# A change to a kernel

A Trainium2 kernel in raw Bass. Each change is traced through the code before it is run; then its result is given, and at the end why.

## The inputs

From the reference program:

~~~python
D_MODEL = 1024
BATCH = 1
SEQ = 512
DEPTH = 2
CHUNK = 64
ROPE_THETA = 10000.0
EPS = 1e-6
NEG = -1e30
N_BRANCH = 3
A_HEADS = 8
A_KV_HEADS = 2
A_HEAD_DIM = 64
A_WINDOW = 128
A_WIN_CHUNKS = A_WINDOW // CHUNK
A_WIDTH = A_HEADS * A_HEAD_DIM
A_KV_WIDTH = A_KV_HEADS * A_HEAD_DIM
B_HEADS = 4
B_KEY_DIM = 64
B_VAL_DIM = 128
B_GATE_RANK = 16
B_GATE_TAU = 16.0
B_KW = B_HEADS * B_KEY_DIM
B_WIDTH = B_HEADS * B_VAL_DIM
C_HEADS = 8
C_Q_RANK = 256
C_KV_RANK = 128
C_NOPE = 64
C_ROPE = 32
C_V = 64
C_WIDTH = C_HEADS * C_V
Q_BLOCK = 128
IN_SIZES = (
    A_WIDTH, A_KV_WIDTH, A_KV_WIDTH, A_WIDTH,
    B_KW, B_KW, B_WIDTH, B_GATE_RANK, B_WIDTH,
    C_Q_RANK, C_KV_RANK, C_ROPE, C_WIDTH,
    N_BRANCH * D_MODEL,
)
IN_WIDTH = sum(IN_SIZES)
kernel_name = "hybrid_swa_gla_mla_gated_merge"
_drawn_inputs = setup_inputs
def setup_inputs(seed: int = 0) -> dict:
    key = jax.random.key(seed)
    ks = jax.random.split(key, 18)
    f32 = jnp.float32
    def nrm(k, shape, scale):
        return jax.random.normal(k, shape, f32) * scale
    return {
        "x": nrm(ks[0], (BATCH, SEQ, D_MODEL), 1.0),
        "norm_g": 1.0 + nrm(ks[1], (DEPTH, D_MODEL), 0.02),
        "w_in": nrm(ks[2], (DEPTH, D_MODEL, IN_WIDTH), D_MODEL ** -0.5),
        "a_sinks": nrm(ks[3], (DEPTH, A_HEADS), 0.5),
        "w_oa": nrm(ks[4], (DEPTH, A_WIDTH, D_MODEL), A_WIDTH ** -0.5),
        "w_alpha": nrm(ks[5], (DEPTH, B_GATE_RANK, B_KW), B_GATE_RANK ** -0.5),
        "b_alpha": nrm(ks[6], (DEPTH, B_KW), 0.1),
        "b_head_g": 1.0 + nrm(ks[7], (DEPTH, B_VAL_DIM), 0.02),
        "w_ob": nrm(ks[8], (DEPTH, B_WIDTH, D_MODEL), B_WIDTH ** -0.5),
        "cq_g": 1.0 + nrm(ks[9], (DEPTH, C_Q_RANK), 0.02),
        "w_uq": nrm(ks[10], (DEPTH, C_Q_RANK, C_HEADS * (C_NOPE + C_ROPE)), C_Q_RANK ** -0.5),
        "ckv_g": 1.0 + nrm(ks[11], (DEPTH, C_KV_RANK), 0.02),
        "w_ukv": nrm(ks[12], (DEPTH, C_KV_RANK, C_HEADS * (C_NOPE + C_V)), C_KV_RANK ** -0.5),
        "w_oc": nrm(ks[13], (DEPTH, C_WIDTH, D_MODEL), C_WIDTH ** -0.5),
        "w_out": nrm(ks[14], (DEPTH, D_MODEL, D_MODEL), D_MODEL ** -0.5),
        "final_g": 1.0 + nrm(ks[15], (D_MODEL,), 0.02),
    }
def setup_inputs(seed=0):
    import zlib
    import numpy as np
    out = dict(_drawn_inputs(seed))
    spreads = {}
    factors = {'norm_g': 2.807,
     'a_sinks': 64.0,
     'b_alpha': 2.679,
     'b_head_g': 6.168,
     'cq_g': 8.0,
     'ckv_g': 8.0,
     'final_g': 8.214}
    for name, (base, spread) in spreads.items():
        noise = np.random.default_rng([zlib.crc32(name.encode()), seed]).standard_normal(out[name].shape)
        drawn = base * np.exp(spread * noise) if base else spread * noise
        out[name] = __import__('jax').numpy.asarray(drawn.astype(out[name].dtype))
    for name, factor in factors.items():
        out[name] = (out[name] * factor).astype(out[name].dtype)
    return out
~~~

## The kernel

This version passes the check below. Parts that the changes do not touch are left out, as marked.

~~~python
from contextlib import ExitStack
import numpy as np
import concourse.bass as bass
from concourse import mybir
F32 = mybir.dt.float32
F32R = mybir.dt.float32r
ALU = mybir.AluOpType
ACT = mybir.ActivationFunctionType
AX_X = mybir.AxisListType.X
DEPTH, D, S, CHUNK, P = 2, 1024, 512, 64, 128
EPS, NEG = 1e-6, -1e30
KT = D // P
TT = S // P
NC = S // CHUNK
A_HEADS, A_KV, A_DH = 8, 2, 64
GROUP = A_HEADS // A_KV
B_HEADS, B_DK, B_DV, B_RANK, B_TAU = 4, 64, 128, 16, 16.0
C_HEADS, C_QR, C_KVR, C_NOPE, C_ROPE, C_V = 8, 256, 128, 64, 32, 64
C_DH = C_NOPE + C_ROPE
A_SCALE, C_SCALE = A_DH ** -0.5, C_DH ** -0.5
BR = 512 // P
PX = 0
PC = [1, 2, 7]
PN1 = [3, 4, 5, 6]
PQA = [8, 9, 14, 15]
PQB = [10, 11]
PN2 = [12, 13, 16, 17]
PG = [18, 34, 53]
PM = [22, 38, 57]
PO = [30, 49, 65]
PUKV, PUQ = 46, 47
PW = 69
PIECES = 77
RAW = HL = 3
LATE = 2
TURN_PARTS, SP_PARTS, ACT_PARTS = 16, 8, 12
WARM = 6
def outputs_of(p):
    if p in PN1 or p in PN2:
        return 0
    if any(o <= p < o + 4 for o in PO):
        return 2
    return {PUKV: 8, PUQ: 3, PUQ + 1: 3}.get(p, 1)
def first_output(p):
    return sum(outputs_of(q) for q in range(p))
def act_reads(p, o):
    return (p == PUKV and o % 2 == 0) or (p, o) == (PUQ, 2) or p == PUQ + 1
def by_act(r):
    return sum(first_output(p) + o < r for p in (PUKV, PUQ, PUQ + 1) for o in range(outputs_of(p)) if act_reads(p, o))
def by_dve(r):
    return r - by_act(r)
def emptied_by(r):
    by_scalar = by_act(r + 1) > by_act(r)
    return not by_scalar, by_scalar
def signals_before(p):
    return sum(max(outputs_of(q), 1) for q in range(p))
def gate_index(p):
    for b in range(3):
        if PG[b] <= p < PG[b] + 4:
            return b, p - PG[b]
        if PM[b] <= p < PM[b] + 8:
            return b, 4 + p - PM[b]
    return None
C_SETS = (((1, 0, 0), (1, 1, 256)), ((0, 0, 0), (2, 0, 128)), ((0, 1, 0), (2, 1, 128)), ((3, 0, 0),), ((3, 1, 0),))
MIXED = (1, 2)
def make_schedule():
    todo = [("begin", 0)]
    def piece(*ps):
        for p in ps:
            for q in range(4):
                todo.append(("quarter", 4 * p + q))
    def half(p, n):
        todo.extend(("quarter", 4 * p + 2 * n + q) for q in range(2))
    def step(*names):
        for name, i in names:
            todo.append((name, i))
# ... lines 77 to 132 left out
    def quarters(n):
        for _ in range(min(n, len(fill))):
            q = fill.pop(0)
            todo.append(("quarter", q))
            g = gate_index(q // 4)
            if q % 4 == 3 and g is not None:
                b, j = g
                todo.append(("tanh", 12 * b + j))
                if 1 <= j < BR:
                    todo.append(("silu", BR * b + j - 1))
                if j == BR - 1:
                    todo.append(("silu", BR * b + j))
    fill = [4 * p + q for p in [*range(PO[0], PO[0] + 4), *range(PG[1], PG[1] + 12)] for q in range(4)]
    def spread(events):
        done = 0
        for at, *steps in events:
            quarters(at - done)
            done = at
            todo.extend(steps)
        quarters(len(fill))
# ... lines 153 to 207 left out
SCHEDULE = make_schedule()
def make_sends():
    ready = [("turn_a", 1), ("turn_a", 3)] + [("turn_c", y) for y in range(len(C_SETS))]
    behind = [("turn_a", 1), ("turn_a", 3), ("turn_c", 0), ("values_a", 0)] + [("value_c", y) for y in range(len(C_SETS) - 2)]
    sends = {}
    for n in range(len(ready)):
        at = max(SCHEDULE.index(ready[n]), SCHEDULE.index(behind[n]))
        quarter = [i for name, i in SCHEDULE[:at] if name == "quarter"][-1] + 1
        sends.setdefault(quarter // 4 + (2 if quarter % 4 < 2 else 3), []).append(n)
    return sends
SENDS = make_sends()
AUX = [s for s in SCHEDULE if s[0] in ("rms", "latent")]
HEAD_ORDER = (0, 2, 1, 3)
G_X, G_BH, G_CQ, G_CKV, SINKS = 0, 8, 9, 11, 12
PARAMS = 20
IDENT, KEEP = 0, 128
K_TABLE = 130
LATER = 130 + 2 * TT * C_ROPE // 2
CONSTS = LATER + P
class Signal:
    def __init__(self, ctx, nc, name, per_layer, before=0):
        self.sem = ctx.enter_context(nc.semaphore(name))
        self.per_layer, self.before = per_layer, before
    def at(self, layer, n):
        assert n > 0 or self.before > 0, "a wait on a register's value needs it above zero"
        return layer * self.per_layer + (self.before + max(n, 1 - self.before))
def build_hybrid_trunk(nc, x_t, pieces, params, alpha, tables, consts, final_g, out, k_rope_dram, ends_dram):
    with ExitStack() as ctx:
        def sb(name, shape, dt=F32):
            return ctx.enter_context(nc.sbuf_tensor(name, shape, dt))
        def sig(name, per_layer, before=0):
            return Signal(ctx, nc, name, per_layer, before)
# ... lines 240 to 245 left out
        gates = sb("gates", [P, 12, S])
# ... lines 247 to 264 left out
        decay = sb("decay", [P, 2 * NC])
# ... lines 266 to 312 left out
        ends = soft
        log_a = gates[:, 10:12, :].rearrange("p a (t n) -> p (a t) n", t=2)
        log_hi, log_lo = (y[:, 0:2, :].rearrange("p a (t n) -> p (a t) n", t=2) for y in (y_hi, y_lo))
        ring = [ctx.enter_context(nc.psum_tensor(f"ring{i}", [P, S], F32)) for i in range(3)]
        quad = ctx.enter_context(nc.psum_tensor("nat", [P, 4, S], F32))
        nat = [quad[:, i, :] for i in range(4)]
        aux = ctx.enter_context(nc.psum_tensor("aux", [P, S], F32))
# ... lines 320 to 323 left out
        def tokens_of(i, tile):
            if i - TT in MIXED:
                g = i - TT - MIXED[0]
                return tile[:, 2 * g:2 * g + 2, :].rearrange("p f (s r n) -> p s f r n", s=2, r=2)[:, :, :, 0, :]
            t = i if i < TT else C_SETS[i - TT if i == TT else n_sets - 1][0][0]
            return tile[:, 0:BR, t * P:(t + 1) * P]
        def pre_of(i):
            return y_pre[:, :].rearrange("p (s f n) -> p s f n", s=2, f=2) if i - TT in MIXED else \
                y_pre[:, :].rearrange("p (f n) -> p f n", f=BR)
# ... lines 333 to 335 left out
        HEADS = ((0, slice(0, 256)), (1, slice(0, 256)), (0, slice(256, 512)), (1, slice(256, 512)))
# ... lines 337 to 339 left out
        lat_sq_hi, lat_sq_lo = sig("lat_sq_hi", 2), sig("lat_sq_lo", 2)
        hi_split, lo_split = sig("hi_split", PIECES), sig("lo_split", PIECES)
        proj_done = sig("proj_done", signals_before(PIECES), HL + 1)
        proj_free = sig("proj_free", by_dve(first_output(PIECES)), KT)
        ring_act = sig("ring_act", by_act(first_output(PIECES)))
        k_ab_set, k_ab_prod, k_ab_rot, ab_turned = sig("k_ab_set", 4), sig("k_ab_prod", 4), sig("k_ab_rot", 2), sig("ab_turned", 4)
        norm_turned, nat_norm = sig("norm_turned", 4), sig("nat_norm", 1)
# ... lines 347 to 349 left out
        ACT_TILES = KT - LATE
        x_sq, x_acc = sig("x_sq", KT, ACT_TILES), sig("x_acc", KT, KT - LATE)
        warm_set = sig("warm_set", 0)
        sum_hi, sum_lo = sig("sum_hi", 1), sig("sum_lo", 1)
# ... lines 354 to 357 left out
        rstd_set = sig("rstd_set", 1)
        ones_row = sig("ones_row", 1)
        rope_scaled = sig("rope_scaled", 2)
        rope_out = sig("rope_out", 10)
        k_rope_saved, k_rope_placed = sig("k_rope_saved", 16), sig("k_rope_placed", 64)
        q_rope_placed = sig("q_rope_placed", 256)
        gla_soft = sig("gla_soft", 3)
        later_set, log_hi_set, log_lo_set = sig("later_set", 0), sig("log_hi_set", 1), sig("log_lo_set", 1)
        gate_in, gate_log, decay_in, dec_set = sig("gate_in", 1), sig("gate_log", 1), sig("decay_in", 1), sig("dec_set", 1)
        ends_set, ends_saved, ends_placed = sig("ends_set", 1), sig("ends_saved", 32), sig("ends_placed", 32)
        k_dec_set, v_a_set, v_b_set = sig("k_dec_set", TT), sig("v_a_set", TT), sig("v_b_set", TT)
        v_cleared, v_shifted = sig("v_cleared", 1), sig("v_shifted", 32)
        lat_sq, lat_acc, lat_rs = sig("lat_sq", 3), sig("lat_acc", 1), sig("lat_rs", 2)
        lat_norm, lat_hi_set, lat_lo_set = sig("lat_norm", 3), sig("lat_hi_set", 3), sig("lat_lo_set", 3)
        state_in, state_set = sig("state_in", 4), sig("state_set", 2 * NC)
        read_done, read_sq, head_sum = sig("read_done", 4), sig("read_sq", 4), sig("head_sum", 4)
        head_std, head_nat, head_blocks = sig("head_std", 1), sig("head_nat", 4), sig("head_blocks", 4)
        y_pre_set, y_hi_set, y_lo_set = sig("y_pre_set", B_HEADS), sig("y_hi_set", 12), sig("y_lo_set", 12)
        gate_tanh, silu_set = sig("gate_tanh", 36), sig("silu_set", 12)
# ... lines 377 to 384 left out
        POOL_PARTS = TURN_PARTS - ACT_PARTS
# ... lines 386 to 397 left out
        HALF = D // 2
# ... lines 399 to 406 left out
        NA = TT * A_KV
        LN_EXP, SQRT = "natural_log_exp_and_others", "sqrt_and_others"
        SETUP = 16 * 4
        block = ctx.enter_context(nc.Block())
        def place_blocks(engine, group, part, placed):
            i, j = divmod(part, 4)
            dst = turned[group if group < 2 else 2 - group % 2]
            engine.dma_start(dst[32 * j:32 * j + 32, S * i:S * i + S],
                             work[32 * i:32 * i + 32, 3 + j, :]).then_inc(placed.sem, 16)
        @block.sync
        def _(sp):
# ... lines 418 to 432 left out
            for n in range(RAW + 1, DEPTH * PIECES):
                layer, p = divmod(n - RAW, PIECES)
                if p in (PQA[1] + 3, PQA[3] + 3):
                    pair = (PQA[1] + 3, PQA[3] + 3).index(p)
                    sp.wait_ge(rope_out.sem, rope_out.at(layer, 6 + 2 * pair))
                    for hh in range(GROUP):
                        for half in range(2):
                            sp.dma_start(q_a[64 * pair + 32 * half:64 * pair + 32 * half + 32, hh, :],
                                         work[32 * hh:32 * hh + 32, 4 + half, :]).then_inc(q_placed.sem, 16)
                elif p == PQB[0] + 3:
                    sp.wait_ge(ends_set.sem, ends_set.at(layer, 1))
                    for c in range(2):
                        sp.dma_start(ends_dram[:, c:c + 1, :].rearrange("t c n -> c t n"),
                                      ends[CHUNK * c + CHUNK - 1:CHUNK * c + CHUNK, :, :]).then_inc(ends_saved.sem, 16)
                elif p == PQB[0] + 5:
                    sp.wait_ge(ends_saved.sem, ends_saved.at(layer, 32))
                    for j in range(2):
                        sp.dma_start(decay[:, NC * j:NC * j + NC], ends_dram[:, :, j * P:(j + 1) * P].rearrange("t c p -> p (t c)"),
                                      allow_slow_non_contiguous=True).then_inc(ends_placed.sem, 16)
                elif p == PUKV + 3:
                    sp.wait_ge(k_rope_saved.sem, k_rope_saved.at(layer, 16))
                    sp.wait_ge(read_done.sem, read_done.at(layer, 4))
                    for a in range(GROUP):
                        sp.dma_start(k_r[32 * a:32 * a + 32, :], k_rope_dram).then_inc(k_rope_placed.sem, 16)
                elif p == PUQ + 4:
                    sp.wait_ge(rope_out.sem, rope_out.at(layer, 10))
                    for g, half, a in ((g, half, a) for g in range(2) for half in range(2) for a in range(GROUP)):
                        sp.dma_start(q_r[32 * a + 16 * half:32 * a + 16 * half + 16, g, :],
# ... lines 461 to 466 left out
                for group in SENDS.get(p, ()):
# ... lines 468 to 472 left out
                    for n_part in range(SP_PARTS):
                        place_blocks(sp, group, n_part, turned_placed)
                if layer == DEPTH - 1 and PW <= p < PW + 4:
                    m = p - PW
                    sp.wait_ge(x_turned.sem, KT)
                    sp.wait_ge(value_done.sem, value_done.at(layer, TT + n_sets))
                    for b in range(4):
                        sp.dma_start(x_rows[32 * m:32 * m + 32, :, 256 * b:256 * b + 256],
                                     bank_a[32 * b:32 * b + 32, 1024 * m:1024 * m + 1024].rearrange("p (t d) -> p t d", t=TT)
                                     ).then_inc(rows_placed.sem, 16)
                if layer == DEPTH - 1 and p == PW + 4:
                    sp.wait_ge(merge_lo.sem, merge_lo.at(layer, KT))
                    sp.dma_start(gain, final_g).then_inc(gain_loaded.sem, 16)
# ... lines 486 to 496 left out
        def _(pe):
# ... lines 498 to 578 left out
                def row_tile(p, k, t, bank):
                    slot, ts = (layer * PIECES + p) % HL, slice(t * P, (t + 1) * P)
                    cols = slice(k % 2 * HALF, k % 2 * HALF + HALF)
                    pe.matmul(bank, act_hi[:, k, ts], w_hi[:, slot, cols], start=k == 0, stop=False)
                    pe.matmul(bank, act_lo[:, k, ts], w_hi[:, slot, cols], start=False, stop=False)
                    return pe.matmul(bank, act_hi[:, k, ts], w_lo[:, slot, cols], start=False, stop=k == KT - 1)
# ... lines 585 to 632 left out
            def aux_bank(layer, u):
                pe.wait_ge(aux_free.sem, aux_free.at(layer, u))
            def value_a(i, bank):
                for h in range(A_KV):
                    for c in range(2):
                        for r in range(2):
                            out_view = bank[r * 64:r * 64 + 64, 2 * h:2 * h + 2, c * 64:c * 64 + 64]
                            mm = pe.matmul(out_view.rearrange("p a (i n) -> p a i n", i=2),
                                           (v_as, v_a)[c][:, i, h * A_DH:(h + 1) * A_DH],
                                           turned_a[i // 2][:, c, :, 2 * (i % 2) + h, :, r, :].rearrange("p i a n -> p a i n"),
                                           start=True, stop=True)
                return mm
# ... lines 645 to 650 left out
            for layer in range(DEPTH):
                u = 0
                for name, i in SCHEDULE:
# ... lines 654 to 703 left out
                    elif name == "gla_read":
                        pe.wait_ge(state_set.sem, state_set.at(layer, 2 * NC))
                        for t in range(TT):
                            for pair in range(2):
# ... lines 708 to 775 left out
        def _(act):
            def split_hi(layer, p):
                n = layer * PIECES + p
                act.wait_ge(raw_loaded[n % RAW].sem, 16 * (n // RAW + 1))
                act.wait_ge(proj_done.sem, proj_done.at(layer, signals_before(p - HL + 1) if p >= HL else p - HL + 1))
                nc.scalar.activation(w_hi[:, n % HL, :], raw[:, n % RAW, :], ACT.Copy).then_inc(hi_split.sem, 1)
            def rms_of(layer, u, place, dst, n, tmp):
                act.wait_ge(aux_ready.sem, aux_ready.at(layer, u + 1))
                nc.scalar.activation(tmp, aux[:, :], ACT.Ln, scale=1.0 / n, bias=eps[:, 0:1]).then_inc(log_set.sem, 1)
                act.wait_ge(log_set.sem, log_set.at(layer, place + 1))
                nc.scalar.activation(dst, tmp, ACT.Exp, scale=-0.5).then_inc(rough_set.sem, 1)
            def std_of(layer, u, dst, n):
                act.wait_ge(aux_ready.sem, aux_ready.at(layer, u + 1))
                nc.scalar.activation(dst, aux[:, :], ACT.Sqrt, scale=1.0 / n, bias=eps[:, 0:1]).then_inc(aux_free.sem, 1)
            def square(layer, n, buffer_used=True):
                if buffer_used:
                    act.wait_ge(x_acc.sem, x_acc.at(layer, n - 2))
                nc.scalar.activation(sq[n % 2], xt[:, (n - 1 - LATE) % KT, :], ACT.Square).then_inc(x_sq.sem, 1)
            for n in range(2):
                p, cols = HEADS[n]
# ... lines 796 to 799 left out
            def split_x(layer, j):
                act.wait_ge(proj_free.sem, proj_free.at(layer, j + 1 - KT))
                if j < 6:
                    act.wait_ge(act_used.sem, act_used.at(layer, j // 2 - 2))
                elif j == 6:
                    act.wait_ge(proj_done.sem, proj_done.at(layer, 0))
                nc.scalar.activation(act_hi[:, j, :], xt[:, j, :], ACT.Copy,
                                     scale=par_all[:, layer, G_X + j:G_X + j + 1]).then_inc(x_hi.sem, 1)
            def head_hi_part(n):
                p, cols = HEADS[n]
                act.wait_ge(head_loaded[n].sem, 16)
                nc.scalar.activation(w_hi[:, p, cols], raw[:, p, cols], ACT.Copy).then_inc(head_hi.sem, 1)
            head_hi_part(0)
            act.wait_ge(par_loaded.sem, 16)
            for j in range(KT):
                act.wait_ge(x_loaded[j].sem, 16)
                split_x(0, j)
                if j == 1:
                    head_hi_part(1)
                elif j == 2:
                    head_hi_part(2)
                    head_hi_part(3)
                elif j in (3, 4):
                    act.wait_ge(raw_loaded[j - 3].sem, 16)
                    nc.scalar.activation(w_hi[:, j - 3, 512:1024], raw[:, j - 3, 512:1024], ACT.Copy).then_inc(hi_split.sem, 1)
            split_hi(0, 2)
            for n in range(LATE + 1, LATE + 1 + ACT_TILES):
                square(-1, n, buffer_used=n > LATE + 2)
            for layer in range(DEPTH):
                u = 0
                for name, i in SCHEDULE:
                    if name == "begin":
                        for n in range(1, LATE + 1):
                            square(layer, n)
                    elif name == "split_x" and layer + 1 < DEPTH:
                        split_x(layer + 1, i)
                    elif name == "quarter" and i % 4 == 3:
                        p = i // 4
                        if p == PUKV:
                            act.wait_ge(value_done.sem, value_done.at(layer, TT))
                            for o in range(0, 8, 2):
                                act.wait_ge(proj_done.sem, proj_done.at(layer, signals_before(p) + o + 1))
                                nc.scalar.activation(v_c[:, o // 2, :], ring[(first_output(p) + o) % 3][:, :],
                                                     ACT.Copy).then_inc(ring_act.sem, 1)
                        if p in (PUQ, PUQ + 1):
                            for o in ((2,) if p == PUQ else range(3)):
                                g, f = (0, 0) if p == PUQ else divmod(o + 1, 2)
                                act.wait_ge(proj_done.sem, proj_done.at(layer, signals_before(p) + o + 1))
                                nc.scalar.activation(q_n[:, g, f, :], ring[(first_output(p) + o) % 3][:, :],
                                                     ACT.Copy).then_inc(ring_act.sem, 1)
                        if p + HL < PIECES:
                            split_hi(layer, p + HL)
                        elif layer + 1 < DEPTH:
                            split_hi(layer + 1, p + HL - PIECES)
                        if p == PC[2]:
                            act.wait_ge(proj_free.sem, proj_free.at(layer, by_dve(first_output(p) + 1)))
                            act.wait_ge(lat_acc.sem, lat_acc.at(layer, 1))
                            nc.scalar.activation(lat_hi[:, 0, :], sq_sum, ACT.Copy).then_inc(lat_sq_hi.sem, 1)
                            nc.scalar.activation(sq[0], latent[:, 2, :], ACT.Square).then_inc(lat_sq.sem, 1)
                            act.wait_ge(lat_sq.sem, lat_sq.at(layer, 3))
# ... lines 860 to 866 left out
                        if p == PN2[3]:
                            act.wait_ge(proj_done.sem, proj_done.at(layer, signals_before(p) + 1))
                            for t in range(TT):
                                nc.scalar.activation(v_b[:, t, :], nat[t][:, :], ACT.Copy,
                                                     scale=rstd_nat[:, t:t + 1]).then_inc(v_b_set.sem, 1)
                        if p >= PO[2] and p < PO[2] + 4:
                            for o in range(2):
                                j = 2 * (p - PO[2]) + o
                                act.wait_ge(merged_set.sem, merged_set.at(layer, KT + j + 1))
                                nc.scalar.activation(act_hi[:, j, :], merged[:, j, :], ACT.Copy,
                                                     scale=0.5).then_inc(merge_hi.sem, 1)
                        if layer + 1 < DEPTH and PW < p <= PW + KT - LATE:
                            act.wait_ge(proj_free.sem, proj_free.at(layer, by_dve(first_output(p))))
                            square(layer, LATE + p - PW)
                        if layer == DEPTH - 1 and p == PW + 3:
                            for t in range(TT):
                                act.wait_ge(rows_added.sem, t + 1)
                                nc.scalar.activation(squares[:, t, :], out_first[:, t, :], ACT.Square,
                                                     accum_out=row_ss[:, t, 0:1]).then_inc(rows_sq.sem, 1)
                        if p == PQB[0]:
                            act.wait_ge(v_a_set.sem, v_a_set.at(layer, TT))
                            act.wait_ge(v_cleared.sem, v_cleared.at(layer, 1))
# ... lines 889 to 892 left out
                    elif name == "early":
                        act.wait_ge(x_acc.sem, x_acc.at(layer, LATE))
                        for n in range(2):
                            act.wait_ge(proj_free.sem, proj_free.at(layer, by_dve(first_output(PC[n]) + 1)))
                            nc.scalar.activation(sq[n], latent[:, n, :], ACT.Square).then_inc(lat_sq.sem, 1)
                        if layer == 0:
                            act.wait_ge(setup_loaded.sem, SETUP)
                            nc.scalar.activation(alpha_all[:, :, :], alpha_raw, ACT.Copy).then_inc(alpha_hi_set.sem, 1)
                    elif name == "turn_ab":
                        act.wait_ge(ab_turned.sem, ab_turned.at(layer, 4))
                        act.wait_ge(ones_row.sem, ones_row.at(layer, 1))
                        for rows in (slice(32, 64), slice(64, 96)):
                            nc.scalar.activation(ab1[rows, :], ab_turn, ACT.Copy).then_inc(ab_doubled.sem, 1)
                    elif name == "tanh":
                        b, j = divmod(i, 12)
                        p = PG[b] + j if j < 4 else PM[b] + j - 4
                        act.wait_ge(proj_free.sem, proj_free.at(layer, by_dve(first_output(p) + 1)))
                        nc.scalar.activation(gates[:, j if j >= 4 else 8 + j, :], gates[:, j, :],
                                             ACT.Tanh).then_inc(gate_tanh.sem, 1)
                    elif name == "sum_split":
                        act.wait_ge(x_acc.sem, x_acc.at(layer, LATE))
                        nc.scalar.activation(lat_hi[:, 1, :], sq_sum, ACT.Copy).then_inc(sum_hi.sem, 1)
                    elif name == "rms":
                        nc.scalar.preload_act_table_set(LN_EXP)
# ... lines 917 to 929 left out
                    elif name == "gla_decay":
                        act.wait_ge(decay_in.sem, decay_in.at(layer, 1))
                        nc.scalar.activation(ends, nat_gate, ACT.Exp).then_inc(ends_set.sem, 1)
                        nc.scalar.activation(dec, nat_gate, ACT.Exp, scale=keep).then_inc(dec_set.sem, 1)
                    elif name == "latent":
# ... lines 935 to 1018 left out
                                     bias=row_bias[:, t:t + 1]).then_inc(rows_std.sem, 1)
                act.wait_ge(rows_rstd.sem, t + 1)
                nc.scalar.activation(out_first[:, t, :], out_first[:, t, :], ACT.Copy,
                                     scale=row_rstd[:, t:t + 1]).then_inc(scaled_act.sem, 1)
            act.wait_ge(scaled_act.sem, TT)
            act.dma_start(out[TT - 1, :, 0:HALF], out_first[:, TT - 1, :]).then_inc(out_sent[1].sem, 16)
        @block.gpsimd
        def _(pool):
            for layer in range(DEPTH):
                pool.wait_ge(head_blocks.sem, head_blocks.at(layer, 4))
                pool.wait_ge(read_done.sem, read_done.at(layer, 4))
                for n_part in range(ACT_PARTS, TURN_PARTS):
                    place_blocks(pool, 0, n_part, head_placed_pool)
                for group in range(2 + n_sets):
                    pool.wait_ge(blocks_set.sem, blocks_set.at(layer, 4 * group + 4))
                    if group < 2:
                        pool.wait_ge(y_pre_set.sem, y_pre_set.at(layer, B_HEADS))
                    elif group > 2:
                        pool.wait_ge(value_done.sem, value_done.at(layer, TT + group - 3))
                    for n_part in range(ACT_PARTS, TURN_PARTS):
                        place_blocks(pool, group, n_part, turned_placed_pool)
        @block.vector
        def _(dve):
            def add_square(layer, n):
                dve.wait_ge(x_sq.sem, x_sq.at(layer, n))
                add(layer, n)
            def add(layer, n):
                if n == LATE + 1:
                    nc.vector.tensor_copy(sq_sum, sq[n % 2]).then_inc(x_acc.sem, 1)
                else:
                    dve.wait_ge(x_acc.sem, x_acc.at(layer, n - 1))
                    nc.vector.tensor_tensor(sq_sum, sq_sum, sq[n % 2], ALU.add).then_inc(x_acc.sem, 1)
            def refine(layer, u, place, y, n):
                dve.wait_ge(rough_set.sem, rough_set.at(layer, place + 1))
                nc.vector.tensor_tensor(y_pre[:, :], y, y, ALU.mult).then_inc(newton.sem, 1)
                dve.wait_ge(newton.sem, newton.at(layer, 2 * place + 1))
                nc.vector.scalar_tensor_tensor(y_pre[:, :], aux[:, :], n * EPS, y_pre[:, :], ALU.add,
                                               ALU.mult).then_inc(aux_free.sem, 1)
                dve.wait_ge(aux_free.sem, aux_free.at(layer, u + 1))
                nc.vector.tensor_scalar(y_pre[:, :], y_pre[:, :], -0.5 / n, 1.5, ALU.mult,
                                        ALU.add).then_inc(newton.sem, 1)
                dve.wait_ge(newton.sem, newton.at(layer, 2 * place + 2))
                return nc.vector.tensor_tensor(y, y_pre[:, :], y, ALU.mult)
            def split_lo(layer, p):
                if p >= PIECES:
                    layer, p = layer + 1, p - PIECES
                if layer < DEPTH:
                    dve.wait_ge(hi_split.sem, hi_split.at(layer, p + 1))
                    n = layer * PIECES + p
                    nc.vector.tensor_tensor(w_lo[:, n % HL, :], raw[:, n % RAW, :], w_hi[:, n % HL, :].bitcast(F32),
                                            ALU.subtract).then_inc(lo_split.sem, 1)
            def evacuated(layer, p, n=1):
                dve.wait_ge(proj_done.sem, proj_done.at(layer, signals_before(p) + n))
            def gate_branch(layer, i):
                dve.wait_ge(silu_set.sem, silu_set.at(layer, BR * (2 + i // TT)))
                if i > 0:
                    dve.wait_ge(y_lo_set.sem, y_lo_set.at(layer, BR + i))
                out = o_a[i] if i < TT else o_t
                if i - TT in MIXED:
                    out = out.rearrange("p (s f) n -> p s f n", s=2)
                return nc.vector.tensor_tensor(pre_of(i), out, tokens_of(i, gates), ALU.mult)
# ... lines 1080 to 1084 left out
            def split_x(layer, j):
                dve.wait_ge(x_hi.sem, x_hi.at(layer, j + 1))
                nc.vector.scalar_tensor_tensor(act_lo[:, j, :], xt[:, j, :], par_all[:, layer, G_X + j:G_X + j + 1],
                                               act_hi[:, j, :].bitcast(F32), ALU.mult,
                                               ALU.subtract).then_inc(x_lo.sem, 1)
            def head_lo_half(p, cols):
                return nc.vector.tensor_tensor(w_lo[:, p, cols], raw[:, p, cols], w_hi[:, p, cols].bitcast(F32), ALU.subtract)
            dve.wait_ge(head_hi.sem, 1)
            head_lo_half(*HEADS[0]).then_inc(head_lo.sem, 1)
            for j in range(KT):
                split_x(0, j)
                if j in (1, 2):
                    for n in ((1,) if j == 1 else (2, 3)):
                        dve.wait_ge(head_hi.sem, n + 1)
                        head_lo_half(*HEADS[n]).then_inc(head_lo.sem, 1)
                elif j in (3, 4):
                    dve.wait_ge(hi_split.sem, hi_split.at(0, j - 2))
                    head_lo_half(j - 3, slice(512, 1024)).then_inc(lo_split.sem, 1)
            split_lo(0, 2)
            for n in range(LATE + 1, KT + 1):
                add_square(-1, n)
            def add_first_rows():
                dve.wait_ge(rows_placed.sem, 16 * 16)
                for t in range(TT):
                    nc.vector.tensor_tensor(out_first[:, t, :], nat[t], x_rows[:, t, 0:HALF], ALU.add).then_inc(rows_added.sem, 1)
            def gain_first_rows():
                dve.wait_ge(gain_loaded.sem, 16)
                for t in range(TT):
                    dve.wait_ge(rows_sq.sem, t + 1)
                    nc.vector.tensor_tensor(out_first[:, t, :], out_first[:, t, :], gain[:, 0, :],
                                            ALU.mult).then_inc(rows_gained.sem, 1)
                nc.vector.tensor_scalar(row_bias, row_ss[:, :, 0], 1.0 / D, EPS, ALU.mult, ALU.add).then_inc(rows_bias.sem, 1)
# ... lines 1117 to 1130 left out
            for layer in range(DEPTH):
                u = 0
                for name, i in SCHEDULE:
                    if name == "split_x" and layer + 1 < DEPTH:
                        split_x(layer + 1, i)
                    elif name == "begin":
                        for n in range(1, LATE + 1):
                            add_square(layer, n)
                        nc.vector.tensor_scalar(neg_sink[:, :], par_all[:, layer, SINKS:SINKS + A_HEADS], -1.0, None,
                                                ALU.mult).then_inc(sink_neg.sem, 1)
# ... lines 1141 to 1173 left out
                    elif name == "rope_k":
                        dve.wait_ge(proj_free.sem, proj_free.at(layer, by_dve(first_output(PX) + 1)))
                        for g in range(A_KV):
                            rows = slice(32 * g, 32 * g + 32)
# ... lines 1178 to 1221 left out
                            nc.vector.scalar_tensor_tensor(latent[:, n, :], latent[:, n, :], par_all[:, layer, col:col + 1],
                                                           lat_rstd, ALU.mult, ALU.mult).then_inc(lat_norm.sem, 1)
                    elif name == "latent_lo":
                        for n in ((0, 1), (2,))[i]:
                            dve.wait_ge(lat_hi_set.sem, lat_hi_set.at(layer, n + 1))
                            nc.vector.tensor_tensor(lat_lo[:, n, :], latent[:, n, :], lat_hi[:, n, :].bitcast(F32),
                                                    ALU.subtract).then_inc(lat_lo_set.sem, 1)
                    elif name == "gla_state":
                        dve.wait_ge(state_in.sem, state_in.at(layer, TT))
                        dve.wait_ge(ends_placed.sem, ends_placed.at(layer, 32))
                        for c in range(NC):
                            for j in range(2):
                                col = c // 4 * 256 + j * P
                                new = nat[2 * (c // 2 % 2) + c % 2][:, col:col + P]
                                if c == 0:
                                    nc.vector.tensor_copy(state[:, 0, j, :], new).then_inc(state_set.sem, 1)
                                else:
                                    dve.wait_ge(state_set.sem, state_set.at(layer, 2 * (c - 1) + j + 1))
                                    nc.vector.scalar_tensor_tensor(
                                        state[:, c, j, :], state[:, c - 1, j, :], decay[:, j * NC + c:j * NC + c + 1],
                                        new, ALU.mult, ALU.add).then_inc(state_set.sem, 1)
                    elif name == "gla_sum":
# ... lines 1244 to 1292 left out
                    elif name == "score_a":
                        for qt in (2 * i, 2 * i + 1):
# ... lines 1295 to 1301 left out
                            both = quad[:, 2 * par2:2 * par2 + 2, :].rearrange("p g (h n) -> p (g h) n", h=GROUP)
                            nc.vector.tensor_reduce(top[:, par2, :], both, AX_X, ALU.max, negate=True).then_inc(top_set.sem, 1)
                            dve.wait_ge(top_set.sem, top_set.at(layer, 2 * qt + 1))
                            nc.vector.scalar_tensor_tensor(neg_top[:, par2, :], top[:, par2, :], A_SCALE, neg_sink[:, :],
# ... lines 1306 to 1353 left out
                    elif name in ("turn_a", "turn_c"):
# ... lines 1355 to 1361 left out
                        for k in (range(2 * (i % 2), 2 * (i % 2) + 2) if name == "turn_a" else range(4)):
# ... lines 1363 to 1368 left out
                            nc.vector.transpose(blocks[:, :, k, :, :].rearrange("p j h r -> p h j r"),
                                                prob[k].rearrange("p (h j c) -> p h j c", h=GROUP, j=4)
                                                ).then_inc(blocks_set.sem, 1)
                    elif name == "turn_x" and layer == DEPTH - 1:
                        dve.wait_ge(blocks_set.sem, blocks_set.at(layer, n_steps))
                        for j in range(4 * i, 4 * i + 4):
# ... lines 1375 to 1378 left out
                        nc.vector.tensor_tensor(tokens_of(i, y_lo), pre_of(i), tokens_of(i, y_hi).bitcast(F32),
                                                ALU.subtract).then_inc(y_lo_set.sem, 1)
                    elif name == "gate_a":
                        dve.wait_ge(value_done.sem, value_done.at(layer, i + 1))
                        gate_branch(layer, i).then_inc(o_read.sem, 1)
                    elif name == "gate_c":
                        dve.wait_ge(value_done.sem, value_done.at(layer, TT + i + 1))
                        gate_branch(layer, TT + min(i, TT - 1)).then_inc(o_read.sem, 1)
                    elif name == "quarter" and i % 4 == 1:
                        if (layer, i) != (0, 1) and i // 4 != PUKV:
                            split_lo(layer, i // 4 + 2)
                    elif name == "quarter" and i % 4 == 3:
                        p = i // 4
                        res = ring[first_output(p) % 3][:, :]
                        g = gate_index(p)
                        if g is not None:
                            b, j = g
                            evacuated(layer, p)
                            if j >= 8:
# ... lines 1398 to 1504 left out
ROWS_ORDER = [P * j + 32 * b + c for b in range(4) for j in range(KT) for c in range(32)]
# ... lines 1506 to 1509 left out
    def put(layer, p, w, cols, tiles=None):
        w = w[:, cols].reshape(-1, P, len(cols))
        w = w if tiles is None else w[tiles]
        out[layer, p, :, :w.shape[0] * w.shape[2]] = w.transpose(1, 0, 2).reshape(P, -1)
# ... lines 1514 to 1551 left out
def rotary_tables():
    out = np.zeros((P, 4, S), np.float32)
    pos = np.arange(S, dtype=np.float32)
    for n, dim in enumerate((A_DH, C_ROPE)):
        inv = (10000.0 ** (-np.arange(0, dim, 2) / dim)).astype(np.float32)
        ang = (inv[:, None] * pos[None, :]).astype(np.float32)
        reps = P // len(inv)
        out[:, 2 * n] = np.tile(np.cos(ang), (reps, 1))
        out[:, 2 * n + 1] = np.tile(np.sin(ang), (reps, 1))
    return out
# ... lines 1562 to 1575 left out
def kernel(x, norm_g, w_in, a_sinks, w_oa, w_alpha, b_alpha, b_head_g, w_ob, cq_g, w_uq, ckv_g, w_ukv, w_oc, w_out,
# ... lines 1577 to 1590 left out
    for at in (32, 48, 64):
# ... lines 1592 to 1603 left out
    aps = [nc.dram_tensor(name, a.shape, mybir.dt.from_np(a.dtype), kind="ExternalInput").ap()
           for name, a in arrays.items()]
    out = nc.dram_tensor("out", (TT, P, D), F32, kind="ExternalOutput").ap()
    k_rope_dram = nc.dram_tensor("k_rope_dram", (C_ROPE, S), F32, kind="Internal").ap()
    ends_dram = nc.dram_tensor("ends_dram", (TT, 2, B_HEADS * B_DK), F32, kind="Internal").ap()
# ... lines 1609 to 1613 left out
~~~

## The check

Each version is built for the chip and then run in the instruction-level simulator with its race detector on. The run must end, and the outputs must be finite and agree with the reference within bounds. A version can fail by a data race, a semaphore race, a deadlock, NaN or inf, wrong values, a read of memory that it has not written, or a refusal by the build. The simulator fills memory that was never written with NaN and refuses most reads of bytes that still belong to an earlier tile. The race detector takes semaphore waits and drains, with what follows from them, as order. Queue order serves between TensorE's matmuls and transposes, except in the row-tile case below; on another engine it does not order a compute instruction's write after an earlier compute instruction's read, whatever the distance. It also counts as data races, when nothing orders them, two engines on one PSUM bank and 32-partition quadrant, reads included; two matmuls from different row tiles of one tiling mode into one bank and quadrant; and two Pool instructions in which different Q7 cores both read or both write the same 16 partitions, the cores being counted from each operand's start partition. A wait on an engine's compute instruction covers its earlier compute instructions. Most reads of SBUF or PSUM bytes last written under another tensor's name are refused, padding included.

## Change 1, to the kernel above

~~~diff
--- before.py
+++ after.py
@@ -364,7 +364,7 @@
         gla_soft = sig("gla_soft", 3)
         later_set, log_hi_set, log_lo_set = sig("later_set", 0), sig("log_hi_set", 1), sig("log_lo_set", 1)
         gate_in, gate_log, decay_in, dec_set = sig("gate_in", 1), sig("gate_log", 1), sig("decay_in", 1), sig("dec_set", 1)
-        ends_set, ends_saved, ends_placed = sig("ends_set", 1), sig("ends_saved", 32), sig("ends_placed", 32)
+        ends_set, ends_saved, ends_placed = sig("ends_set", 1), sig("ends_saved", 32), sig("ends_placed", 64)
         k_dec_set, v_a_set, v_b_set = sig("k_dec_set", TT), sig("v_a_set", TT), sig("v_b_set", TT)
         v_cleared, v_shifted = sig("v_cleared", 1), sig("v_shifted", 32)
         lat_sq, lat_acc, lat_rs = sig("lat_sq", 3), sig("lat_acc", 1), sig("lat_rs", 2)
@@ -439,16 +439,6 @@
                         for half in range(2):
                             sp.dma_start(q_a[64 * pair + 32 * half:64 * pair + 32 * half + 32, hh, :],
                                          work[32 * hh:32 * hh + 32, 4 + half, :]).then_inc(q_placed.sem, 16)
-                elif p == PQB[0] + 3:
-                    sp.wait_ge(ends_set.sem, ends_set.at(layer, 1))
-                    for c in range(2):
-                        sp.dma_start(ends_dram[:, c:c + 1, :].rearrange("t c n -> c t n"),
-                                      ends[CHUNK * c + CHUNK - 1:CHUNK * c + CHUNK, :, :]).then_inc(ends_saved.sem, 16)
-                elif p == PQB[0] + 5:
-                    sp.wait_ge(ends_saved.sem, ends_saved.at(layer, 32))
-                    for j in range(2):
-                        sp.dma_start(decay[:, NC * j:NC * j + NC], ends_dram[:, :, j * P:(j + 1) * P].rearrange("t c p -> p (t c)"),
-                                      allow_slow_non_contiguous=True).then_inc(ends_placed.sem, 16)
                 elif p == PUKV + 3:
                     sp.wait_ge(k_rope_saved.sem, k_rope_saved.at(layer, 16))
                     sp.wait_ge(read_done.sem, read_done.at(layer, 4))
@@ -823,6 +813,7 @@
                     act.wait_ge(raw_loaded[j - 3].sem, 16)
                     nc.scalar.activation(w_hi[:, j - 3, 512:1024], raw[:, j - 3, 512:1024], ACT.Copy).then_inc(hi_split.sem, 1)
             split_hi(0, 2)
+            split_hi(0, HL)
             for n in range(LATE + 1, LATE + 1 + ACT_TILES):
                 square(-1, n, buffer_used=n > LATE + 2)
             for layer in range(DEPTH):
@@ -847,7 +838,9 @@
                                 act.wait_ge(proj_done.sem, proj_done.at(layer, signals_before(p) + o + 1))
                                 nc.scalar.activation(q_n[:, g, f, :], ring[(first_output(p) + o) % 3][:, :],
                                                      ACT.Copy).then_inc(ring_act.sem, 1)
-                        if p + HL < PIECES:
+                        if (layer, p) == (0, PX):
+                            pass
+                        elif p + HL < PIECES:
                             split_hi(layer, p + HL)
                         elif layer + 1 < DEPTH:
                             split_hi(layer + 1, p + HL - PIECES)
@@ -904,6 +897,8 @@
                         for rows in (slice(32, 64), slice(64, 96)):
                             nc.scalar.activation(ab1[rows, :], ab_turn, ACT.Copy).then_inc(ab_doubled.sem, 1)
                     elif name == "tanh":
+                        if i == 0:
+                            act.wait_ge(ends_saved.sem, ends_saved.at(layer, 32))
                         b, j = divmod(i, 12)
                         p = PG[b] + j if j < 4 else PM[b] + j - 4
                         act.wait_ge(proj_free.sem, proj_free.at(layer, by_dve(first_output(p) + 1)))
@@ -1025,6 +1020,15 @@
         @block.gpsimd
         def _(pool):
             for layer in range(DEPTH):
+                pool.wait_ge(ends_set.sem, ends_set.at(layer, 1))
+                for c in range(2):
+                    pool.dma_start(ends_dram[:, c:c + 1, :].rearrange("t c n -> c t n"),
+                                  ends[CHUNK * c + CHUNK - 1:CHUNK * c + CHUNK, :, :]).then_inc(ends_saved.sem, 16)
+                pool.wait_ge(ends_saved.sem, ends_saved.at(layer, 32))
+                for j, r in ((j, r) for j in range(2) for r in (0, 64)):
+                    pool.dma_start(decay[r:r + 64, NC * j:NC * j + NC],
+                                  ends_dram[:, :, j * P + r:j * P + r + 64].rearrange("t c p -> p (t c)"),
+                                  allow_slow_non_contiguous=True).then_inc(ends_placed.sem, 16)
                 pool.wait_ge(head_blocks.sem, head_blocks.at(layer, 4))
                 pool.wait_ge(read_done.sem, read_done.at(layer, 4))
                 for n_part in range(ACT_PARTS, TURN_PARTS):
@@ -1101,7 +1105,9 @@
                     dve.wait_ge(hi_split.sem, hi_split.at(0, j - 2))
                     head_lo_half(j - 3, slice(512, 1024)).then_inc(lo_split.sem, 1)
             split_lo(0, 2)
-            for n in range(LATE + 1, KT + 1):
+            add_square(-1, LATE + 1)
+            split_lo(0, HL)
+            for n in range(LATE + 2, KT + 1):
                 add_square(-1, n)
             def add_first_rows():
                 dve.wait_ge(rows_placed.sem, 16 * 16)
@@ -1228,7 +1234,8 @@
                                                     ALU.subtract).then_inc(lat_lo_set.sem, 1)
                     elif name == "gla_state":
                         dve.wait_ge(state_in.sem, state_in.at(layer, TT))
-                        dve.wait_ge(ends_placed.sem, ends_placed.at(layer, 32))
+                        dve.wait_ge(ends_saved.sem, ends_saved.at(layer, 32))
+                        dve.wait_ge(ends_placed.sem, ends_placed.at(layer, 64))
                         for c in range(NC):
                             for j in range(2):
                                 col = c // 4 * 256 + j * P
@@ -1385,7 +1392,7 @@
                         dve.wait_ge(value_done.sem, value_done.at(layer, TT + i + 1))
                         gate_branch(layer, TT + min(i, TT - 1)).then_inc(o_read.sem, 1)
                     elif name == "quarter" and i % 4 == 1:
-                        if (layer, i) != (0, 1) and i // 4 != PUKV:
+                        if (layer, i) not in ((0, 1), (0, 5)) and i // 4 != PUKV:
                             split_lo(layer, i // 4 + 2)
                     elif name == "quarter" and i % 4 == 3:
                         p = i // 4
~~~

### Trace

1. Hunks in order.
   - `ends_placed` goes from 32 to 64 per layer.
   - SP loses its branches at `p == PQB[0] + 3` (13) and `p == PQB[0] + 5` (15).
   - ACT gains `split_hi(0, HL)` ahead of the first squares: `w_hi` slot 0, `raw` slot 0, `hi_split`.
   - ACT skips the split at layer 0, p = 0.
   - ACT waits on `ends_saved` at tanh 0.
   - Pool gains two DMAs `ends` -> `ends_dram` and four DMAs `ends_dram` -> `decay`.
   - DVE puts `split_lo(0, HL)` after the first added square.
   - DVE waits on `ends_saved` and on `ends_placed` 64 in `gla_state`.
   - DVE skips `split_lo` at (0, 5).

2. `ends_placed` counts. The Pool loop runs (j, r) = (0,0), (0,64), (1,0), (1,64), four DMAs of 16, so 64 per layer. `ends_placed.at(0, 64)` is 64 and `at(1, 64)` is 128. The only printed waiter uses 64. The full count is what the Trainium skill's DMA page requires as the sign that all data has landed, and 64 is reachable only when all four have finished. `ends_saved` stays at 2 x 16 = 32 and 64.

3. Do the four pieces cover `decay`? For j = 0 they fill partitions 0:64 and 64:128 of columns 0:8 from `ends_dram` columns 0:64 and 64:128. For j = 1 they fill columns 8:16 from 128:192 and 192:256. The source view is [64, 8]: p steps 1, t steps 512 and c steps 256, so (t c) merges into step 256, count 8. The old [128, 8] transfer is reproduced. The last source dimension is strided, so each DMA has 512 single-element runs, and `allow_slow_non_contiguous=True` is kept. Both sides are F32, so there is no cast. The Trainium skill's hang page warns of too many descriptors for the Pool carveout. It gives no printed bound per DMA, so only a small risk stays here.

4. The first two DMAs read partition 63, then 127, of `ends`, each [1, 4, 256]. `ends` is `soft`, written by ACT with `.then_inc(ends_set.sem, 1)`, and Pool waits on `ends_set.at(layer, 1)`. The read of `ends_dram` follows `pool.wait_ge(ends_saved.sem, ...32)`. This is the completion wait that two dependent DMAs need, since the queue gives no order.

5. Can Pool be stuck at its new first wait? In layer 0 it has no earlier duty. ACT's `gla_decay` needs `decay_in`, made before any state or read, while Pool's former first duty waits on `head_blocks` and `read_done`, both later. In layer 1 Pool arrives after its last group of layer 0. The printed loop needs nothing of layer 1 to get there.

6. Layer 1 overwrites `ends_dram` and `decay`. Are the old reads over? Pool itself waits on `read_done` of layer 0. PE's `gla_read` waits on `state_set` 16, and DVE made those after `ends_placed` 64, so the DRAM reads are complete. The last `decay` reader is a DVE instruction in that same `state_set` count, so Pool's wait covers it too. Both are closed before the layer-1 DMAs.

7. What did the SP blocks order for other engines? SP waited on `ends_saved` at n - RAW = 15 in the same iteration that deals with piece n = 18 = `PG[0]`. So gate piece 18, and every later one, used to arrive after `ends` had been read. The declaration of `soft` is left out; it may alias part of `gates`. Tanh 0 writes `gates[:, 8, :]`, the first ACT write of a gate. It now waits on `ends_saved` 32 directly, and later ACT writes follow it.

8. Could that ACT wait deadlock, with tanh 0 before `gla_decay` in ACT's order? In the passing code tanh 0 waits on `proj_free` of piece 18. Piece 18 needs SP past its wait on `ends_saved`, hence past `ends_set`, which ACT gives in `gla_decay`. Had tanh 0 stood first, the passing code would hang. Therefore `gla_decay` precedes it and Pool can finish.

9. Could DVE overwrite `soft` while its read is pending? DVE now waits on `ends_saved` in `gla_state`. If an evacuation of piece 18 into `gates[:, 0, :]` preceded `gla_state` and aliased `soft`, it would race. The wait on tanh 0, whose output is plane 8, fits an alias at plane 8 or above instead. DVE's own evacuation into plane 8 is piece 26 (j = 8), after silu has used the tanh values there. The declaration and the evacuation's waits are partly left out, so a residue stays.

10. Other orders through SP: the q_a sends at 12 and 18 wait on `rope_out`, the k_r send on `k_rope_saved` and `read_done`, and the q_r send on `rope_out`. None names the removed waits. `dec` and `ends` both read `nat_gate`, and `dec_set` comes after `ends_set` on ACT.

11. `split_hi(0, 3)`: n = 3, n % 3 = 0, `raw_loaded[0]` at 16 * 2 = 32, `proj_done.at(0, signals_before(1))` = 4 + 1 = 5. The loop on SP starts at n = 4, so piece 3 is issued in left-out lines. Its slot is free once DVE has done the piece-0 lower parts at j = 3, before either new instruction. Piece 0's completion on PE needs all x splits and the head halves. ACT and DVE finish those before the new lines.

12. Does PE need a square to end piece 0? `sum_split` and `early`, steps inside the schedule, wait on `x_acc.at(layer, LATE)`. The schedule and first_pieces are partly left out. Piece 0 is a raw projection, and no printed wait ties it to `x_acc`.

13. ACT against DVE: ACT splits 3 (`hi_split` = 4), then squares 3 and 4. DVE waits on `x_sq.at(-1, 3)` = -8 + 6 + 3 = 1, adds, and then `split_lo(0, 3)` waits on `hi_split` 4, already given. Square 5 needs `x_acc.at(-1, 3)` = 1, given by that add. DVE continues at n = 4 with `x_acc` 1, and the last trip n = 8 waits on `x_sq` 6. No cycle forms.

14. Slot hazards: `w_hi` slot 0 is rewritten after `proj_done` 5, so PE's reads are over. `w_lo` slot 0 is rewritten after `hi_split` 4, which follows that same ACT wait. DVE's read of old `w_hi` slot 0 precedes PE's completion of piece 0 through the head and `lo_split` signals.

15. Is any split doubled or lost? ACT at layer 0, p = 0 would have made piece 3 and now passes; p = 1 makes piece 4. DVE skips i = 1 (piece 2) and i = 5 (piece 3), and i = 9 makes piece 4. Layer 1 keeps both, since only layer 0 is excluded. `hi_split` and `lo_split` still rise in piece order.

16. Weighing: the counts agree, both moved chains carry completion waits, and the order lost with the SP blocks is restored by the waits at tanh 0 and in `gla_state`. The riskiest new access is Pool's DMA read of `ends` against later writers of `soft`, closed by `act.wait_ge(ends_saved.sem, ends_saved.at(layer, 32))` as far as the printed lines show. Lesser doubts are the Pool descriptor volume and the unseen alias. The forecast is a pass.

Verdict before the run: it passes the check (chance of passing: 82 in 100).

### Result

The version passed the check. It also gave the right result on a Trainium2 chip.

## Why change 1 passed

A near version failed with a data race:

~~~text
RaceCondition: Single-core race (core 0)
WRITE(gates) without proper synchronization with prior op READ(gates) that updates ends_saved to 16, but this WRITE only waited on ends_saved >= 0. The prior op is SDMA packets on SWDGE queue 0 (qPoolDynamic) engines 0,1,2,3,4,5,6,7,8,9,10,11,12,13,14,15 (#0 on engine 0).
Prior Instruction I-6905 :  PL DMACopy wait:S[ends_set]>=1 out=[dt.float32@ends_dram_set:[[512, 4], [1, 1], [1, 256]]] in=[dt.float32@gates_set+391168:[[6144, 1], [256, 4], [1, 256]]] queue=qPoolDynamic mode=Copy oob_is_err=True cce_op=AluOpType.bypass single_packet=False ant_dge_precooked=False  update:S[ends_saved]+=16
[cut]
~~~

From that version to this one:

~~~diff
--- before.py
+++ after.py
@@ -898,5 +898,5 @@
                             nc.scalar.activation(ab1[rows, :], ab_turn, ACT.Copy).then_inc(ab_doubled.sem, 1)
                     elif name == "tanh":
-                        if i == 4:
+                        if i == 0:
                             act.wait_ge(ends_saved.sem, ends_saved.at(layer, 32))
                         b, j = divmod(i, 12)
~~~

The easiest break is tanh 0 overwriting `ends` while Pool's DMA still reads it. In the message the source is `gates_set+391168` with a row of 6144 elements: 63 * 6144 + 4096, so partition 63, plane 8, and 4 * 256 elements cover planes 8 and 9. `ends` therefore lies in `gates`. `gates[:, j if j >= 4 else 8 + j, :]` makes tanh 0 and 1 write planes 8 and 9.

Before the change SP waited on `ends_saved` at `p == PQB[0] + 5`, its iteration n = 18, and piece 18 feeds tanh 0. That likely held the write back; the load line is left out. Moving the DMAs to Pool removed this order. The wait under `if i == 0:` replaces it.

The near version waited only at `i == 4`. Its message reports a WRITE of `gates` that "only waited on ends_saved >= 0" against the read that "updates ends_saved to 16". The writer is cut; likely tanh 0, since tanh 4 writes plane 4.

The rule, from the message and the DMA skill page: a write over a DMA's source that nothing else orders after the DMA must wait for the completion semaphore, in full, and here that is 32 for the two DMAs. This version passed in the simulator and gave the right result on a chip.

The trace in hindsight. The forecast was right. Step 7 decided it: the lost order through SP and the direct wait at tanh 0. Steps 7 and 9 left the alias open; the near version's message settles it at planes 8 and 9. Step 7 also rested on SP's left-out load line for piece 18. Steps 11 and 12 rested on the left-out first loads and projection; the pass settles those for the simulator, and the chip gave the right result. The descriptor doubt of step 3 is settled for these four DMAs by the chip run. Recounted and right: 64 for `ends_placed`, 512 runs per piece, 5 for `proj_done`, 32 for `raw_loaded[0]`, 1 and 6 in step 13.

To carry over. When a DMA moves to another queue, list what the old queue's waits held back indirectly, such as later loads, and check that the first overwrite of the DMA's source now waits on its full completion count.
